# A change to a kernel

A Trainium2 kernel in Tile. Each change is traced through the code before it is run; then its result is given, and at the end why.

## The inputs

From the reference program:

~~~python
D_MODEL = 1024
BATCH = 1
SEQ = 256
DEPTH = 2
GRID_W = 64
CTX_LEN = 256
HEAD_DIM = 64
DIFF_HEADS = 4
DIFF_V_DIM = 2 * HEAD_DIM
WIN_Q_HEADS = 8
WIN_KV_HEADS = 2
WINDOW = 128
WIN_BLOCK = 128
Q_BLOCK = 128
ROPE_BASE = 10000.0
DIFF_QK_W = DIFF_HEADS * 2 * HEAD_DIM
DIFF_VW = DIFF_HEADS * DIFF_V_DIM
WIN_Q_W = WIN_Q_HEADS * HEAD_DIM
WIN_KV_W = WIN_KV_HEADS * HEAD_DIM
Q_W = DIFF_QK_W + WIN_Q_W
KV_W = DIFF_QK_W + DIFF_VW + 2 * WIN_KV_W
ATTN_PROJ_W = Q_W + KV_W
MIX_W = DIFF_VW + WIN_Q_W
HYENA_ORDER = 2
SHORT_CONV = 3
FILTER_EMB = 33
FILTER_HID = 64
FILTER_OUT_SCALE = 0.05
DECAY_TARGET = 1e-2
FAST_DECAY_PCT = 0.3
SLOW_DECAY_PCT = 1.5
N_EXPERTS = 16
N_GROUPS = 4
EXPERTS_PER_GROUP = N_EXPERTS // N_GROUPS
TOP_K = 2
EXPERT_FF = 1024
MOE_BLOCK = 128
LN_EPS = 1e-5
DEEPNORM_ALPHA = (2 * DEPTH) ** 0.25
DEEPNORM_BETA = (8 * DEPTH) ** -0.25
NEG_INF = -1e30
kernel_name = 'hybrid_diffattn_wingqa_hyena_groupmoe'
~~~

The reference program's inputs, by name, type and shape:

~~~text
x: float32 [1, 256, 1024]
c: float32 [1, 1024]
ctx: float32 [1, 256, 1024]
c_ctx: float32 [1024]
mod_w: float32 [2, 1024, 6144]
mod_b: float32 [2, 6144]
ln_g: float32 [2, 2, 1024]
ln_b: float32 [2, 2, 1024]
attn_w_in: float32 [1, 1024, 2304]
attn_lambda: float32 [1, 4, 64]
attn_subln_g: float32 [1, 128]
attn_sink: float32 [1, 8]
attn_w_out: float32 [1, 1024, 1024]
hy_w_in: float32 [1, 1024, 3072]
hy_conv_w: float32 [1, 3, 3072]
hy_conv_b: float32 [1, 3072]
hy_ffn_w_in: float32 [1, 33, 64]
hy_ffn_w_hid: float32 [1, 2, 64, 64]
hy_ffn_b: float32 [1, 3, 64]
hy_sin_freq: float32 [1, 3, 64]
hy_ffn_w_out: float32 [1, 64, 4096]
hy_skip: float32 [1, 2, 1024]
hy_w_out: float32 [1, 1024, 1024]
router_w: float32 [1024, 16]
router_bias: float32 [16]
exp_w_gate: float32 [2, 16, 1024, 1024]
exp_w_up: float32 [2, 16, 1024, 1024]
exp_w_down: float32 [2, 16, 1024, 1024]
~~~

## The kernel

This version passes the check below. Parts that the changes do not touch are left out, as marked.

~~~python
import math
from contextlib import ExitStack
import concourse.bass as bass
import concourse.tile as tile
from concourse import mybir
F32 = mybir.dt.float32
F32R = mybir.dt.float32r
BF16 = mybir.dt.bfloat16
I32 = mybir.dt.int32
AF = mybir.ActivationFunctionType
ALU = mybir.AluOpType
AX = mybir.AxisListType
ET = mybir.EngineType
PSUM = bass.MemoryType.PSUM
DRAM = bass.MemoryType.DRAM
N, D, NE, FF = 256, 1024, 16, 1024
KC = D // 128
ALPHA = 4 ** 0.25
EPS = 1e-5
LAM_INIT = 0.8 - 0.6 * math.exp(0.0)
NEG = -1e30
BIG = 1e30
PAD = -3e38
RING = 12
MORE = [4, 5]
DENSE = 2
ORDER = [2, 3, 4, 5, 6, 7, 8, 9, 10, 11, 12, 13]
# ... lines 28 to 38 stand in the diff
FQ = 256
IOTAS = [32, 64]
MAGIC = 12582912.0
C_HI = 6.28125
C_LO = 2 * math.pi - 6.28125
PI_F = 3.1415925
OI = 0
OIO = 128
OKEY = OIO + 128 * len(IOTAS)
OI16 = OKEY + 16
OCAP = OI16 + 16
BKEEP = OCAP + 16
# ... lines 51 to 54 left out
def emit(tc, I, O):
# ... lines 56 to 58 left out
    with es:
        cp = es.enter_context(tc.tile_pool(name="cp", bufs=1))
# ... lines 61 to 66 left out
        def abank(i=None):
            if i is None:
                i = bturn[0]
                bturn[0] = (i + 1) % 6
            return accp.tile([128, 512], F32, name=f"acc{i}", tag=f"acc{i}")
# ... lines 72 to 77 left out
        slots = {"turn": RING - 1, "more": 0}
# ... lines 79 to 98 left out
        def load(src, shape, slot=None):
# ... lines 100 to 134 left out
        xs = cp.tile([128, 2, D], F32, name="xs")
        rw = cp.tile([128, KC, NE], F32, name="rw")
        rb = cp.tile([128, NE], F32, name="rb")
# ... lines 138 to 150 left out
        def setup(ip):
# ... lines 152 to 155 left out
            act.dma_start(out=xs, in_=I["x"].rearrange("o (t p) d -> p (o t) d", p=128))
# ... lines 157 to 174 left out
            pool.dma_start(out=rb, in_=I["router_bias"][None, :].to_broadcast([128, NE]))
# ... lines 176 to 204 left out
        def mod_vec(l, v):
# ... lines 206 to 220 left out
            def done():
                if v % 2 == 0:
                    sums[l] = abank()
# ... lines 224 to 231 left out
        def mod_fin(l, s, bank):
            mr = md.tile([128, 512], F32, name="mr", tag="mr")
            evac(mr, bank, "v")
# ... lines 235 to 254 left out
        def mod_first():
            for h in range(2):
                bank = abank()
                for i in range(4):
# ... lines 259 to 262 left out
                    for k in range(2):
                        for v in range(2):
                            j = 2 * k + v
                            pe.matmul(bank[32 * j:32 * j + 32, :], cz[:, 2 * i + k, :], w[:, k, v], start=(i == 0), stop=(i == 3),
                                      tile_position=(0, 32 * j))
                mr = md.tile([128, 512], F32, name="mr", tag="mr")
                evac(mr, bank, "v")
# ... lines 270 to 287 left out
        def ln_stats(r, e=0):
            st = sm.tile([128, 2, 6], F32, name="st")
            for hf in range(2):
                dve.bn_stats(st[:, hf, :], r[:, 512 * hf:512 * hf + 512])
# ... lines 292 to 298 left out
        def ln_core(r, xn, e=0, halves=1):
            mv, rs = ln_stats(r, e)
            w_ = D // halves
            for h in range(halves):
                s_ = slice(w_ * h, w_ * h + w_)
                dve.tensor_scalar(out=xn[:, s_], in0=r[:, s_], scalar1=mv[:, 0:1], scalar2=rs, op0=ALU.subtract, op1=ALU.mult)
        def transpose_affine(dstT, xn, sc, sh, t, bank=mbank):
            for c0 in range(0, KC, 4):
                tb = bank()
# ... lines 308 to 316 left out
            return a_.ins, d_.ins
# ... lines 318 to 325 left out
        def stage_h2():
            return hp.tile([128, 2, D], F32, name="h2", tag="h2")
        def mixer_tail(l, stage, mixT, wout, R):
            g1b = mod_bc(stage, l, 0, "g1b", sp)
            early = expert_loads(l, 0, most=MORE[l], new=True)
# ... lines 331 to 333 left out
            h2 = stage_h2()
            lg = abank()
            rws = stage.tile([128, KC, 32], F32, name="rws", tag="rws")
            dve.memset(rws, 0.0)
            dve.tensor_tensor(out=rws[:, :, 0:16], in0=rw, in1=ca[:, :, None].to_broadcast([128, KC, NE]), op=ALU.mult)
# ... lines 339 to 343 left out
            def project(t, banks, kh):
                for kc, hf in kh:
                    m = pe.matmul(banks[hf], mixT[:, kc, 128 * t:128 * t + 128], wout[kc // 2][:, kc % 2, 512 * hf:512 * hf + 512],
                                  start=(kc == 0), stop=(kc == KC - 1))
                return m.ins
            def normalize(t, banks):
                r = rr_[t]
                for hf in range(2):
                    s_ = slice(512 * hf, 512 * hf + 512)
                    dve.tensor_tensor(out=r[:, s_], in0=banks[hf], in1=g1b[:, s_], op=ALU.mult)
                    dve.scalar_tensor_tensor(out=r[:, s_], in0=xs[:, t, s_], scalar=ALPHA, in1=r[:, s_],
                                             op0=ALU.mult, op1=ALU.add)
                ln_core(r, h2[:, t, :], halves=2)
            def logits(t, engs):
                for c0 in range(0, KC, 4):
                    tb = mbank()
                    for dc in range(c0, c0 + 4):
                        pe.transpose(tb[:, 128 * (dc - c0):128 * (dc - c0) + 128], h2[:, t, 128 * dc:128 * dc + 128], ident)
# ... lines 362 to 370 left out
            prj = [[abank(), abank()] for _ in range(2)]
            project(0, prj[0], [(kc, hf) for kc in range(KC) for hf in range(2)])
            normalize(0, prj[0])
            m = project(1, prj[1], [(kc, hf) for hf in range(2) for kc in range(KC)])
            with tc.issue_after(m):
# ... lines 376 to 380 left out
            first = expert_loads(l, 0, have=early)
# ... lines 382 to 391 left out
            R["h2T"] = xnT
# ... lines 393 to 434 left out
            ws = rp.tile([128, 2], F32, name="r_ws", tag="r_ws", bufs=1)
            dve.scalar_tensor_tensor(out=R["sort"][:, 0], in0=rk[:, 32:48], scalar=16.0, in1=keyc, op0=ALU.mult, op1=ALU.add)
            dve.tensor_tensor(out=R["rank"], in0=rk[:, 0:32].rearrange("p (t e) -> p t e", t=2), in1=off, op=ALU.add)
            def weights():
                for t in range(2):
                    dve.scalar_tensor_tensor(out=sc[:, t, :], in0=e_[:, t, :], scalar=rsum[:, t:t + 1], in1=M[:, t, :], op0=ALU.mult, op1=ALU.mult)
                dve.tensor_reduce(out=ws, in_=sc, axis=AX.X, op=ALU.add)
                dve.reciprocal(ws, ws)
                dve.tensor_tensor(out=R["wt"], in0=sc, in1=ws[:, :, None].to_broadcast([128, 2, 16]), op=ALU.mult)
            def permute(mp):
                key, key2, srt = (R["sort"][:, i] for i in range(3))
# ... lines 446 to 448 left out
                ki = R["ints"][:, 2]
                dve.tensor_copy(ki, srt)
                dve.tensor_scalar(out=R["ints"][:, 0], in0=ki, scalar1=4, scalar2=511, op0=ALU.arith_shift_right, op1=ALU.bitwise_and)
                dve.tensor_scalar(out=R["ints"][:, 1], in0=ki, scalar1=15, scalar2=15, op0=ALU.bitwise_and, op1=ALU.bitwise_xor)
                dve.tensor_copy(key, R["ints"][:, 0])
                dve.tensor_tensor(out=key2, in0=key, in1=capc, op=ALU.is_gt)
                dve.tensor_reduce(out=key[:, 0:1], in_=key2, axis=AX.X, op=ALU.max)
                dve.tensor_copy(R["ints"][:, 3], key2)
                dve.tensor_copy(R["ints"][:, 2], key)
                dve.tensor_scalar(out=key2, in0=R["ints"][:, 0], scalar1=key[:, 0:1], scalar2=None, op0=ALU.add)
                dve.tensor_copy(R["ints"][:, 4], key2)
                big, Q = (mp.tile([128, 512], F32, name="s_B", tag=f"{t_}", bufs=1)[:, :n_] for t_, n_ in (("ac", 512), ("yb", 256)))
                big = big.rearrange("p (a b c) -> p a b c", a=2, b=16)
                Q = Q.rearrange("p (b c) -> p b c", b=16)
                num = mp.tile([128, 16], F32, name="s_num", tag="s_num", bufs=1)
                dve.tensor_copy(num, R["ints"][:, 1])
                dve.tensor_tensor(out=Q, in0=num[:, :, None].to_broadcast([128, 16, 16]), in1=i16[:, None, :].to_broadcast([128, 16, 16]),
                                  op=ALU.is_equal)
                for nm in ("rank", "wt"):
                    dve.tensor_tensor(out=big, in0=R[nm][:, :, None, :].to_broadcast([128, 2, 16, 16]),
                                      in1=Q[:, None].to_broadcast([128, 2, 16, 16]), op=ALU.mult)
                    dve.tensor_reduce(out=R[nm + "P"], in_=big, axis=AX.X, op=ALU.add)
            R["permute"], R["weights"] = permute, weights
            return h2, first
        def expert_of(l, nm, idx):
            return I[nm][l, idx] if isinstance(idx, int) else I[nm][l, bass.ds(idx, 1)].rearrange("o k f -> (o k) f")
        def expert_loads(l, idx, have=(), most=12, new=False):
            def src(nm, i):
                return expert_of(l, nm, idx)[256 * i:256 * i + 256, :].rearrange("(k p) f -> p k f", p=128)
            order = [(nm, i) for i in range(4) for nm in ("exp_w_gate", "exp_w_up")] + [("exp_w_down", i) for i in range(4)]
            ts = list(have)
            for nm, i in order[len(ts):]:
                ts.append(load(src(nm, i), [2, 1024], slot=len(ts) if new else None))
                if len(ts) == most:
                    break
            return ts
        class Expert:
            def __init__(self, mp, S, tab, h2, mod, g2):
                self.S, self.G, self.nn, self.mp, self.tab, self.h2, self.g2 = S, 128 // S, D * S // 128, mp, tab, h2, g2
                self.nb, self.mod = self.nn // 128, mod
                self.bank, self.mis = [abank(i) for i in range(6)], [mbank(i) for i in range(2)]
            def t(self, shape, name, bufs=1):
                return self.mp.tile(shape, F32, name=name, tag=name, bufs=bufs)
            def pick(self, between=None):
                S, nn = self.S, self.nn
                rank, wt = self.tab
                Pu, self.Pw = self.t([128, 2, 64], "Pu"), self.t([128, 2, 128], "Pw", 2)
                for t in range(2):
                    dve.tensor_scalar(out=Pu[:, t, 0:S], in0=iot[S][:, 0:S], scalar1=rank[:, t], scalar2=None, op0=ALU.is_equal)
                if between:
                    between()
                gb = self.mis[0]
                for t in range(2):
                    for j in range(self.G):
                        pe.matmul(gb[S * j:S * j + S, 0:nn], Pu[:, t, 0:S], self.h2[:, t, nn * j:nn * j + nn],
                                  start=(t == 0), stop=(t == 1), tile_position=(0, S * j))
                for t in range(2):
                    dve.tensor_scalar(out=self.Pw[:, t, :], in0=iot[S], scalar1=rank[:, t], scalar2=wt[:, t],
                                      op0=ALU.is_equal, op1=ALU.mult)
                self.xg = self.t([128, 512], "xg")
                evac(self.xg[:, 0:nn], gb[:, 0:nn], "a")
            def turn_in(self):
                S, nn, nb = self.S, self.nn, self.nb
                tb = self.mis[1]
                for b in range(nb):
                    pe.transpose(tb[:, 128 * b:128 * b + 128], self.xg[:, 128 * b:128 * b + 128], ident)
                self.xe = self.t([128, 512], "xe")[:, 0:KC * S].rearrange("p (k s) -> p k s", s=S)
                v = self.xe.rearrange("p (j b) s -> p b j s", b=nb)
                sc, sh = (m.rearrange("p (j b) -> p b j", b=nb)[:, :, :, None].to_broadcast([128, nb, self.G, S]) for m in self.mod)
                dve.tensor_tensor(out=v, in0=tb[:, 0:nn].rearrange("p (b j s) -> p b j s", b=nb, s=S), in1=sc, op=ALU.mult)
                return dve.tensor_tensor(out=v, in0=v, in1=sh, op=ALU.add).ins
            def weights_in(self):
                tb = self.mis[0]
                for t in range(2):
                    pe.transpose(tb[:, 128 * t:128 * t + 128], self.Pw[:, t, :], ident)
                self.PT = self.t([128, N], "PT", 2)
                evac(self.PT, tb[:, 0:N], "v")
            def up(self):
                S, nn, A = self.S, self.nn, self.bank[0:2]
                for kc in range(KC):
                    for m in range(2):
                        w = self.w[kc // 2 * 2 + m][:, kc % 2, :]
                        for j in range(self.G):
                            pe.matmul(A[m][S * j:S * j + S, 0:nn], self.xe[:, kc, :], w[:, nn * j:nn * j + nn],
                                      tile_position=(0, S * j), start=(kc == 0), stop=(kc == KC - 1))
                self.ac = self.t([128, 512], "ac")[:, 0:nn]
                act.activation(self.ac, A[0][:, 0:nn], AF.Silu)
                dve.tensor_tensor(out=self.ac, in0=self.ac, in1=A[1][:, 0:nn], op=ALU.mult)
            def turn_mid(self):
                nb, tb = self.nb, self.bank[0]
                for b in range(nb):
                    pe.transpose(tb[:, 128 * b:128 * b + 128], self.ac[:, 128 * b:128 * b + 128], ident)
                self.aT = self.t([128, 4, 128], "aT")
                evac(self.aT[:, 0:nb], tb[:, 0:self.nn].rearrange("p (a b) -> p a b", b=128), "a")
            def down(self):
                S, G, nn, nb, y = self.S, self.G, self.nn, self.nb, self.bank[2]
                for kc in range(KC):
                    w = self.w[8 + kc // 2][:, kc % 2, :]
                    lhs = self.aT[:, kc % nb, S * (kc // nb):S * (kc // nb) + S]
                    for q in range(G):
                        pe.matmul(y[S * q:S * q + S, 0:nn], lhs, w[:, nn * q:nn * q + nn], tile_position=(0, S * q),
                                  start=(kc == 0), stop=(kc == KC - 1))
                self.yb = self.t([128, 512], "yb")
                g2b, g2r = self.g2
                if S == 32:
                    dve.tensor_tensor(out=self.yb[:, 0:nn], in0=y[:, 0:nn], in1=g2r, op=ALU.mult)
                else:
                    for q in range(G):
                        r = slice(S * q, S * q + S)
                        dve.tensor_tensor(out=self.yb[r, 0:nn], in0=y[r, 0:nn], in1=g2b[r, nn * q:nn * q + nn], op=ALU.mult)
            def back(self):
                S, G, nn = self.S, self.G, self.nn
                ob = [self.bank[i] for i in (4, 5, 3, 2)]
                for t in range(2):
                    for q in range(G):
                        r = slice(S * q, S * q + S)
                        o = ob[q][:, nn * t:nn * t + nn] if S == 32 else ob[2 * t + q]
                        pe.matmul(o, self.PT[r, 128 * t:128 * t + 128], self.yb[r, 0:nn], start=True, stop=True, tile_position=(S * q, 0))
                for q in range(4):
                    if S == 32:
                        x_, o = xs[:, :, nn * q:nn * q + nn], ob[q].rearrange("p (t n) -> p t n", t=2)
                    else:
                        x_, o = xs[:, q // 2, nn * (q % 2):nn * (q % 2) + nn], ob[q]
                    dve.tensor_tensor(out=x_, in0=x_, in1=o, op=ALU.add)
        def dense_loads(l, ix, half, down):
            if down:
                w = expert_of(l, "exp_w_down", ix)
                return [load(w[512 * half + 256 * i:512 * half + 256 * i + 256, :].rearrange("(k p) f -> p k f", p=128), [2, 1024]) for i in range(2)]
            ws = [expert_of(l, nm, ix) for nm in ("exp_w_gate", "exp_w_up")]
            return [[load(w[512 * i:512 * i + 512, 512 * half:512 * half + 512].rearrange("(k p) f -> p k f", p=128), [4, 512]) for i in range(2)]
                    for w in ws]
        def dense_up(mp, bank, ws, h2T):
            hid = mp.tile([128, 4, N], F32, name="hid", tag="hid", bufs=1)
            for fb in range(4):
                b = bank[4 + fb % 2]
                for m in range(2):
                    for kc in range(KC):
                        pe.matmul(b[:, N * m:N * m + N], ws[m][kc // 4][:, kc % 4, 128 * fb:128 * fb + 128], h2T[:, kc, :],
                                  start=(kc == 0), stop=(kc == KC - 1))
                act.activation(hid[:, fb, :], b[:, 0:N], AF.Silu)
                dve.tensor_tensor(out=hid[:, fb, :], in0=hid[:, fb, :], in1=b[:, N:2 * N], op=ALU.mult)
            return hid
        def dense_down(mp, bank, ws, hid, wt, g2b):
            for hf in range(2):
                s_ = slice(512 * hf, 512 * hf + 512)
                for t in range(2):
                    b = bank[4 + t]
                    for fb in range(4):
                        pe.matmul(b, hid[:, fb, 128 * t:128 * t + 128], ws[fb // 2][:, fb % 2, s_], start=(fb == 0), stop=(fb == 3))
                    o = mp.tile([128, 512], F32, name="do", tag="do", bufs=2)
                    dve.scalar_tensor_tensor(out=o, in0=b, scalar=wt[:, t], in1=g2b[:, s_], op0=ALU.mult, op1=ALU.mult)
                    dve.tensor_tensor(out=xs[:, t, s_], in0=xs[:, t, s_], in1=o, op=ALU.add)
        ENG = [ET.PE, ET.Activation, ET.DVE, ET.Pool, ET.SP]
        def moe(l, h2, R, first, filler):
            with tc.tile_pool(name=f"mp{l}", bufs=2, reuse_waits="tile") as mp:
                g2b = mod_bc(mp, l, 1, "g2b", pool)
                g2r = mp.tile([128, 256], F32, name="g2r", tag="g2r", bufs=1)
                for q in range(4):
                    pool.dma_start(out=g2r[32 * q:32 * q + 32, :], in_=mdram[l, 1].rearrange("a b -> (a b)")[None, 256 * q:256 * q + 256].to_broadcast([32, 256]))
                h2T, ints = R["h2T"], R["ints"]
                def place(p):
                    return p if p < 2 else ORDER[p - 2] + 2
                def expert(p):
                    i = place(p)
                    tab = (R["rank"][:, :, 0:1], R["wt"][:, :, 0:1]) if p == 0 else (R["rankP"][:, :, i:i + 1], R["wtP"][:, :, i:i + 1])
                    return Expert(mp, SLOTS[i], tab, h2, (fold[:, l, 0], fold[:, l, 1]), (g2b, g2r))
                def number(row, i, engines, top):
                    return nc.values_load(ints[0:1, row, i:i + 1], engines=engines, min_val=0, max_val=top)
                lng = row_bc(mp, I["ln_g"][l, 0:1, :], "hid", pool)
                lnb = [mp.tile([128, 512], F32, name="do", tag="do", bufs=2) for _ in range(2)]
                for hf in range(2):
                    pool.dma_start(out=lnb[hf], in_=I["ln_b"][l, 0:1, 512 * hf:512 * hf + 512].to_broadcast([128, 512]))
                E = expert(0)
                E.pick(R["weights"])
# ... lines 623 to 665 stand in the diff
                        E.w = expert_loads(l, number(1, place(p), [ET.SP], NE - 1))
                        E.pick()
                        E.turn_in()
                        E.up()
                        E.weights_in()
                        E.turn_mid()
                        E.down()
                        E.back()
                        if p + 1 < NPOS:
                            rare(p + 1)
                        else:
                            with tc.If(number(2, 0, ENG, 1) > 0):
                                beyond()
                def beyond():
                    cap = mp.tile([128, 16], F32, name="cap", tag="cap", bufs=1)
                    dve.tensor_copy(cap, capc)
                    bank = [abank(i) for i in range(6)]
                    with tc.For_i(0, NE):
                        with tc.If(number(3, 0, ENG, 1) > 0):
                            ix = number(1, 0, [ET.SP], NE - 1)
                            wl = mp.tile([128, 2, 1], F32, name="wl", tag="wl", bufs=1)
                            for t in range(2):
                                dve.scalar_tensor_tensor(out=wl[:, t, :], in0=R["rankP"][:, t, 0:1], scalar=cap[:, 0:1], in1=R["wtP"][:, t, 0:1],
                                                         op0=ALU.is_ge, op1=ALU.mult)
                            for half in range(2):
                                hd = dense_up(mp, bank, dense_loads(l, ix, half, 0), h2T)
                                dense_down(mp, bank, dense_loads(l, ix, half, 1), hd, wl, g2b)
                        mv_ = mp.tile([128, 6, 16], F32, name="mv_", tag="mv_", bufs=1)
                        ni = mp.tile([128, 5, 16], I32, name="ni", tag="ni", bufs=1)
                        dve.tensor_copy(ni, ints)
                        dve.tensor_copy(ints[:, :, 0:15], ni[:, :, 1:16])
                        for i, nm in enumerate(("rankP", "wtP")):
                            dve.tensor_copy(mv_[:, 2 * i:2 * i + 2], R[nm])
# ... lines 699 to 705 stand in the diff
                        ln_core(xs[:, t, :], xs[:, t, :], 1)
        hp = es.enter_context(tc.tile_pool(name="hp", bufs=1))
        def hm(shape, nm):
            return hp.tile(shape, F32, name=nm, tag="h2")
        rp = es.enter_context(tc.tile_pool(name="rp", bufs=1))
        def routing_tables():
            r = {nm: rp.tile([128, 2, 16], F32, name=nm, tag=nm, bufs=2) for nm in ("rank", "wt", "rankP", "wtP")}
            r["sort"] = rp.tile([128, 3, 16], F32, name="sort", tag="sort")
            r["ints"] = rp.tile([128, 5, 16], I32, name="ints", tag="ints", bufs=2)
            return r
        R = routing_tables()
        mixT = hm([128, KC, N], "mixT")
        with tc.tile_pool(name="s0", bufs=1) as s0:
# ... lines 719 to 725 left out
            for dc in range(KC):
                tb = mbank()
                for t in range(4):
                    src = xs[:, t, :] if t < 2 else ctx3[:, t - 2, :]
# ... lines 730 to 732 left out
            for h in mod_first():
                dcs = slice(4 * h, 4 * h + 4)
# ... lines 735 to 747 left out
            def tmp(nm="tmp"):
# ... lines 749 to 760 left out
            def proj(c0, width, toks, fin):
                st = {}
                def piece(t):
# ... lines 764 to 768 left out
                    bank = abank()
                    for kc in range(KC):
                        pe.matmul(bank[:, 0:width], hT[:, kc, 128 * t:128 * t + 128], st["w"][kc // per][:, kc % per, :],
                                  start=(kc == 0), stop=(kc == KC - 1))
                    fin(t, bank)
                return [lambda t=t: piece(t) for t in toks]
            def fin_ka(t, bank):
                o = tmp()
                if t < 2:
                    do_rope(o.rearrange("p (h g d) -> p h g d", d=64, g=2), bank.rearrange("p (h g d) -> p h g d", d=64, g=2), t, 8)
                else:
                    evac(o, bank, "a")
# ... lines 781 to 784 left out
            def fin_q(dst, pair):
                def fin(t, bank):
                    o = s0.tile([128, 4, 3, 64], F32, name="zq", tag="zq")
                    pool.memset(o[:, :, 1, :], 0.0)
                    do_rope(o[:, :, 0::2, :], pair(bank), t, 8)
                    for half in range(2):
                        tb = mbank()
                        for b in range(4):
                            src = o[:, b].rearrange("p c d -> p (c d)")[:, 64 * half:64 * half + 128]
                            pe.transpose(tb[:, 128 * b:128 * b + 128], src, ident)
                        evac(dst(half)[:, :, 128 * t:128 * t + 128], tb.rearrange("p (a b) -> p a b", a=4), "a")
# ... lines 796 to 798 left out
            def fin_va(t, bank):
                evac(va[:, t, :], bank, "a")
            def fin_kw(t, bank):
                o = tmp()[:, 0:128]
                v4 = lambda x_: x_.rearrange("p (a g d) -> p a g d", g=2, d=64)
                if t < 2:
                    do_rope(v4(o), v4(bank[:, 0:128]), t, 2)
                else:
                    evac(o, bank[:, 0:128], "a")
# ... lines 808 to 810 left out
                evac(vw[:, t, :], bank[:, 128:256], "a")
# ... lines 812 to 819 left out
            def diff_scores(h, qc):
                mx = sm.tile([128, 2], F32, name="mx")
                sums = sm.tile([128, 2], F32, name="sums")
                bk = [abank(), abank()]
# ... lines 824 to 844 left out
            def win_scores(hp_, qc):
# ... lines 846 to 848 left out
                bk = [abank(), abank()]
# ... lines 850 to 893 left out
            kb = [abank() for _ in range(4)]
# ... lines 895 to 943 left out
        if True:
            wo = out_weights(I["attn_w_out"][0])
            rmore = more_ring(0)
            with tc.tile_pool(name="s0b", bufs=1, reuse_waits="tile") as s0b:
                h2, first = mixer_tail(0, s0b, mixT, wo, R)
# ... lines 949 to 951 left out
        def filt_mlp():
# ... lines 953 to 966 left out
            hid = zT
            kdim = 33
            for a in range(3):
                b = mbank()
                w = hfi if a == 0 else hfh[:, a - 1, :]
                pe.matmul(b[0:64, 0:N], w, hid[0:kdim, :], start=True, stop=True)
# ... lines 973 to 982 left out
                hid, kdim = h, 64
# ... lines 984 to 987 left out
            fl_state["hs"] = hs
        def spec_loads(o, q):
            c0 = FQ * q
            fwo = fp.tile([128, FQ], F32, name="fwo", tag="fwo")
            fov = I["hy_ffn_w_out"][0].rearrange("k (a o c) -> a k o c", a=2, o=2)
            for a in range(2):
                pool.dma_start(out=fwo[64 * a:64 * a + 64, :], in_=fov[a, :, o, c0:c0 + FQ])
            if o == 0:
                fl_state["dec"] = fp.tile([128, 2, FQ], F32, name="dec", tag="dec")
                pool.dma_start(out=fl_state["dec"], in_=I["cst_decay"][:, c0:c0 + FQ].rearrange("(t p) c -> p t c", p=128))
            skr = fp.tile([1, FQ], F32, name="skr", tag="skr")
            pool.dma_start(out=skr, in_=I["hy_skip"][:, o, c0:c0 + FQ])
            fl_state["in"] = fwo, fl_state["dec"], skr
        def filt_spec(o, q):
            hs, FF = fl_state["hs"], fl_state["FF"]
            c0 = FQ * q
            fwo, dec, skr = fl_state["in"]
            PM = fp.tile([128, 2, 2, FQ], F32, name="PM", tag="PM")
            for t in range(2):
                b = abank()
                for a in range(2):
                    pe.matmul(b[:, FQ * a:FQ * a + FQ], hs[:, a, 128 * t:128 * t + 128], fwo, start=True, stop=True)
                dve.tensor_tensor(out=PM[:, t], in0=b[:, 0:2 * FQ].rearrange("p (a c) -> p a c", a=2),
                                  in1=dec[:, t, None, :].to_broadcast([128, 2, FQ]), op=ALU.mult)
            dve.tensor_tensor(out=PM[0:1, 0, 0, :], in0=PM[0:1, 0, 0, :], in1=skr, op=ALU.add)
            sg = fp.tile([128, 4, FQ], F32, name="stg", tag="stg")
            for c in range(4):
                b = abank()
                for t in range(2):
                    pe.matmul(b[:, 0:FQ], FF[:, t, c, :], PM[:, t, c % 2, :], start=(t == 0), stop=(t == 1))
                evac(sg[:, c, :], b[:, 0:FQ], "v")
            pool.dma_start(out=spec[o, :, :, c0:c0 + FQ].rearrange("j p c -> p j c"), in_=sg)
        oq = [(o, q) for q in range(D // FQ) for o in range(2)]
        def filler(p):
            if p == 0:
                filt_mlp()
                spec_loads(*oq[0])
            for i in [i for i, p_ in enumerate(FILL) if p_ == p]:
                filt_spec(*oq[i])
                if i + 1 < len(oq):
                    spec_loads(*oq[i + 1])
        def win_tile(s, i, slot=None):
            return load(wi[512 * i:512 * i + 512, 512 * s:512 * s + 512].rearrange("(k p) n -> p k n", p=128), [4, 512], slot=slot)
# ... lines 1031 to 1037 stand in the diff
            hTh = hm([128, KC, N], "hTh")
            with tc.tile_pool(name="s1a", bufs=1) as sa:
                x1T = sa.tile([128, 2, D], F32, name="x1T")
                vT = sa.tile([128, 2, D], F32, name="vT")
                scr = {nm: sa.tile([128, 2, 512], F32, name=nm) for nm in ("ed", "su", "ms", "md")}
                hT = sa.tile([128, KC, N], F32, name="hT1", tag="hT1")
# ... lines 1044 to 1050 stand in the diff
                    wsp[s] = [[wtile().rearrange("p (k n) -> p k n", k=4) for _ in range(2)] for w in ws]
                    for i in range(2):
                        for k in range(0, 4, 2):
                            split(ws[i][:, k:k + 2], wsp[s][i][1][:, k:k + 2], wsp[s][i][0][:, k:k + 2], pool if (i, k) in WPOOL[s] else dve)
                win_loads(0)
                for t in range(2):
                    last = transpose_affine(hT, xs, fold1[:, 0], fold1[:, 1], t, abank if t else mbank)
                with tc.issue_after(last[0]), tc.issue_after(last[1]):
                    for t in range(2):
                        split(hT[:, :, 128 * t:128 * t + 128], hTh[:, :, 128 * t:128 * t + 128], hTl[:, :, 128 * t:128 * t + 128])
                    win_loads(1)
                gb = sa.tile([128, 2, D], F32, name="gb", tag="Y", bufs=2)
                for a, nm in enumerate(("ln_g", "ln_b")):
                    pool.dma_start(out=gb[:, a], in_=I[nm][0, 1:2, :].to_broadcast([128, D]))
# ... lines 1065 to 1069 left out
                def win(s):
                    for cc in range(4):
                        ch = 4 * s + cc
                        b = abank()
# ... lines 1074 to 1080 left out
                        act.activation(u, b[:, 0:N], AF.Identity, bias=ccol[:, 72 + ch:73 + ch], scale=ccol[:, 24 + ch:25 + ch])
                        dve.scalar_tensor_tensor(out=u[:, 1:N], in0=b[:, 0:N - 1], scalar=ccol[:, ch:ch + 1], in1=u[:, 1:N],
                                                 op0=ALU.mult, op1=ALU.add)
                        dve.scalar_tensor_tensor(out=u[:, 0:N - 1], in0=b[:, 1:N], scalar=ccol[:, 48 + ch:49 + ch], in1=u[:, 0:N - 1],
                                                 op0=ALU.mult, op1=ALU.add)
                        if s < 4:
                            tb = mbank()
                            for t in range(2):
                                pe.transpose(tb[:, 128 * t:128 * t + 128], u[:, t::2], ident)
                            dst = vT if s < 2 else x1T
                            c1 = 128 * (ch % 8)
# ... lines 1092 to 1097 stand in the diff
                    for c in range(2):
                        be, bg = abank(), abank()
                        pe.matmul(be, FW[:, c, :], src[:, 0, s_], start=True, stop=True)
                        pe.matmul(bg, FW[:, 2 + c, :], src[:, 1, s_], start=True, stop=True)
                        act.activation(ed[:, c], be, AF.Copy)
                        dve.tensor_tensor(out=su[:, c], in0=bg, in1=ed[:, c], op=ALU.add)
                        dve.tensor_tensor(out=ed[:, c], in0=ed[:, c], in1=bg, op=ALU.subtract)
                    prods = []
                    eng = dve
                    for nm, v, H in (("ms", su, sp_[0]), ("md", ed, sp_[1])):
                        sh = [128, 2, 512]
                        m = scr[nm]
                        eng.tensor_tensor(out=m, in0=v, in1=H[:, 0:1, s_].to_broadcast(sh), op=ALU.mult)
                        eng.tensor_tensor(out=v, in0=v, in1=H[:, 1:2, s_].to_broadcast(sh), op=ALU.mult)
                        eng.tensor_tensor(out=m[:, 0], in0=m[:, 0], in1=v[:, 1], op=ALU.subtract)
                        eng.tensor_tensor(out=m[:, 1], in0=m[:, 1], in1=v[:, 0], op=ALU.add)
# ... lines 1114 to 1120 stand in the diff
                    for t in range(2):
                        b = abank()
                        for c in range(2):
                            pe.matmul(b, IW[:, 2 * t + c, :], Y[:, t, c, :], start=(c == 0), stop=(c == 1))
                        dve.tensor_tensor(out=vT[:, t, s_], in0=b, in1=x1T[:, t, s_], op=ALU.mult)
                def inv2(Y, s):
                    for cc in range(4):
                        b = abank()
                        for t in range(2):
                            for c in range(2):
                                pe.matmul(b[:, 128 * t:128 * t + 128], Y[:, t, c, 128 * cc:128 * cc + 128], IW[:, 2 * t + c, :],
                                          start=(c == 0), stop=(c == 1))
                        ch = 4 * s + cc
                        eo = lambda a: a[:, ch, :].rearrange("p (j t) -> p t j", t=2)
                        dve.tensor_tensor(out=eo(z2T), in0=b[:, 0:N].rearrange("p (t j) -> p t j", t=2), in1=eo(x2c), op=ALU.mult)
                win(0)
                sp0 = spec_load(0)
# ... lines 1138 to 1146 stand in the diff
                inv1(A0, 0)
                sp1 = spec_load(1)
                win_loads(4)
                win(3)
                inv1(A1, 1)
                B0 = fwd(vT, sp1, 0)
                win_loads(5)
                hTl2 = sa.tile([128, KC, N], F32, name="hTl2", tag="hT1")
                act.activation(r_(hTl2[:, :, :]), hTl, AF.Copy)
                x2c = sa.tile([128, KC, N], F32, name="x2c", tag="x2c")
# ... lines 1157 to 1165 left out
            with tc.tile_pool(name="s1b", bufs=1, reuse_waits="tile") as s1b:
                h2, first = mixer_tail(1, s1b, z2T, wo, R)
        gp = es.enter_context(tc.tile_pool(name="gp", bufs=1, reuse_waits="tile", side="right"))
        gbf = gp.tile([128, 2, D], F32, name="gbf")
        for a, nm in enumerate(("ln_g", "ln_b")):
            pool.dma_start(out=gbf[:, a], in_=I[nm][1, 1:2, :].to_broadcast([128, D]))
        moe(1, h2, R, first, None)
        ov = O["out"].rearrange("o (t p) d -> p (o t) d", p=128)
        st = [ln_stats(xs[:, t, :], 1) for t in range(2)]
        for t in range(2):
            mv, rs = st[t]
            for hf in range(2):
                s_ = slice(512 * hf, 512 * hf + 512)
                dve.scalar_tensor_tensor(out=xs[:, t, s_], in0=xs[:, t, s_], scalar=mv[:, 0:1], in1=gbf[:, 0, s_], op0=ALU.subtract, op1=ALU.mult)
                dve.scalar_tensor_tensor(out=xs[:, t, s_], in0=xs[:, t, s_], scalar=rs, in1=gbf[:, 1, s_], op0=ALU.mult, op1=ALU.add)
                if t:
                    (act if hf else sp).dma_start(out=ov[:, t, s_], in_=xs[:, t, s_])
            if t == 0:
                sp.dma_start(out=ov[:, t, :], in_=xs[:, t, :])
# ... lines 1185 to 1222 left out
def kernel(**inputs):
# ... lines 1224 to 1227 left out
    arrays, I = {}, {}
    every = {k: np.ascontiguousarray(inputs[k]) for k in _INS}
    every.update(constants())
    for name, a in every.items():
        arrays[f"in_{name}"] = a
        I[name] = nc.dram_tensor(f"in_{name}", a.shape, mybir.dt.from_np(a.dtype), kind="ExternalInput").ap()
# ... lines 1234 to 1238 left out
~~~

## The check

Each version is built for the chip and then run in the instruction-level simulator with its race detector on. The run must end, and the outputs must be finite and agree with the reference within bounds. A version can fail by a data race, a semaphore race, a deadlock, NaN or inf, wrong values, a read of memory that it has not written, or a refusal by the build. The simulator fills memory that was never written with NaN and refuses most reads of bytes that still belong to an earlier tile. Tile gives a tile its slot at its first write; tiles of one tag take their slots in the order in which the code first writes them, while other ready work may be reordered; a deadlock over slots is found when the kernel is built.

## Change 1, to the kernel above

~~~diff
--- before.py
+++ after.py
@@ -28,11 +28,12 @@
 NPOS = 2 + len(ORDER)
 SLOTS = [32, 32, 256, 256, 64, 64] + [32] * 10
 PIECES = {1 + i: (i // 4, i // 2 % 2, i % 2) for i in range(4 * DENSE)}
-FILL = [0, 8, 9, 9, 10, 10, 11, 11]
+FILL = [0, 0, 4, 6, 8, 8, 9, 9]
 MODS = (12, 34)
 MLAG = 2
 RLAG = 3
-RARE = 12
+RARE = 10
+NEST = 8
 NAHEAD = 1
 WPOOL = [[]] * 6
 WSPLIT = [1, 2, 3, 4, 5]
@@ -623,43 +624,6 @@
                 with tc.issue_after(E.turn_in()):
                     R["permute"](mp)
                 second = expert_loads(l, 1, most=MORE[l])
-                hid, last = {}, None
-                for p in range(RARE):
-                    if p == 0:
-                        E.w = first
-                    else:
-                        ix = number(1, place(p), [ET.SP], NE - 1) if p > 1 else 1
-                        E.w = expert_loads(l, ix, have=second if p == 1 else (), most=8)
-                        if p in PIECES:
-                            r, half, down = PIECES[p]
-                            dw = dense_loads(l, number(1, 2 + r, [ET.SP], NE - 1), half, down)
-                        E.w = expert_loads(l, ix, have=E.w)
-                    E.up()
-                    if last:
-                        last.back()
-                    nxt = expert(p + 1) if p + 1 < RARE else None
-                    if nxt:
-                        nxt.pick()
-                    if p == 0:
-                        for t in range(2):
-                            dve.tensor_tensor(out=xs[:, t, :], in0=h2[:, t, :], in1=lng, op=ALU.mult)
-                            for hf in range(2):
-                                s_ = slice(512 * hf, 512 * hf + 512)
-                                dve.tensor_tensor(out=xs[:, t, s_], in0=xs[:, t, s_], in1=lnb[hf], op=ALU.add)
-                    E.turn_mid()
-                    if p in PIECES:
-                        if down:
-                            dense_down(mp, E.bank, dw, hid[r], R["wtP"][:, :, 2 + r:3 + r], g2b)
-                        else:
-                            hid[r] = dense_up(mp, E.bank, dw, h2T)
-                    if filler:
-                        filler(p)
-                    if nxt:
-                        nxt.turn_in()
-                    E.weights_in()
-                    E.down()
-                    E, last = nxt, E
-                last.back()
                 def rare(p):
                     with tc.If(number(4, place(p), ENG, N + 1) > 0):
                         E = expert(p)
@@ -699,7 +663,50 @@
                             dve.tensor_copy(R[nm][:, :, 0:15], mv_[:, 2 * i:2 * i + 2, 1:16])
                         dve.tensor_copy(mv_[:, 4], cap)
                         dve.tensor_copy(cap[:, 0:15], mv_[:, 4, 1:16])
-                rare(RARE)
+                hid, last = {}, None
+                for p in range(RARE):
+                    if p == NEST:
+                        last.back()
+                        last = None
+                        rare(RARE)
+                        E = expert(p)
+                        E.pick()
+                        E.turn_in()
+                    if p == 0:
+                        E.w = first
+                    else:
+                        ix = number(1, place(p), [ET.SP], NE - 1) if p > 1 else 1
+                        E.w = expert_loads(l, ix, have=second if p == 1 else (), most=8)
+                        if p in PIECES:
+                            r, half, down = PIECES[p]
+                            dw = dense_loads(l, number(1, 2 + r, [ET.SP], NE - 1), half, down)
+                        E.w = expert_loads(l, ix, have=E.w)
+                    E.up()
+                    if last:
+                        last.back()
+                    nxt = expert(p + 1) if p + 1 < RARE and p + 1 != NEST else None
+                    if nxt:
+                        nxt.pick()
+                    if p == 0:
+                        for t in range(2):
+                            dve.tensor_tensor(out=xs[:, t, :], in0=h2[:, t, :], in1=lng, op=ALU.mult)
+                            for hf in range(2):
+                                s_ = slice(512 * hf, 512 * hf + 512)
+                                dve.tensor_tensor(out=xs[:, t, s_], in0=xs[:, t, s_], in1=lnb[hf], op=ALU.add)
+                    E.turn_mid()
+                    if p in PIECES:
+                        if down:
+                            dense_down(mp, E.bank, dw, hid[r], R["wtP"][:, :, 2 + r:3 + r], g2b)
+                        else:
+                            hid[r] = dense_up(mp, E.bank, dw, h2T)
+                    if filler:
+                        filler(p)
+                    if nxt:
+                        nxt.turn_in()
+                    E.weights_in()
+                    E.down()
+                    E, last = nxt, E
+                last.back()
                 act.activation(dumm, epsc[:, 0:1], AF.Sqrt)
                 if l == 0:
                     for t in range(2):
@@ -1031,7 +1038,7 @@
         with tc.tile_pool(name="fp", bufs=1, reuse_waits="tile", side="right") as fp:
             wi = I["hy_w_in"][0]
             moe(0, h2, R, first, filler)
-            ws0 = [win_tile(0, i, -1) for i in range(NAHEAD)]
+            ws0 = [win_tile(j // 2, j % 2, -1) for j in range(NAHEAD)]
         less_ring(rmore)
         R = routing_tables()
         if True:
@@ -1044,7 +1051,7 @@
                 hTl = sa.tile([128, KC, N], F32, name="hTl", tag="x2c")
                 wsp = {}
                 def win_loads(s):
-                    ws = [win_tile(s, i) if s or i >= NAHEAD else ws0[i] for i in range(2)]
+                    ws = [ws0[j] if j < NAHEAD else win_tile(s, j % 2) for j in (2 * s, 2 * s + 1)]
                     if s not in WSPLIT:
                         wsp[s] = [(w, w) for w in ws]
                         return
@@ -1092,6 +1099,7 @@
                             evac(dst[:, :, c1:c1 + 128], tb[:, 0:N].rearrange("p (a b) -> p a b", a=2), "a")
                 def spec_load(o):
                     return [load(spec[o, 2 * i:2 * i + 2].rearrange("a p c -> p a c"), [2, 1024]) for i in range(2)]
+                st_ = {}
                 def fwd(src, sp_, s):
                     s_ = slice(512 * s, 512 * s + 512)
                     ed, su = scr["ed"], scr["su"]
@@ -1114,7 +1122,8 @@
                         prods.append(m)
                     Y = sa.tile([128, 2, 2, 512], F32, name="Y", tag="Y", bufs=2)
                     for c, op in enumerate((ALU.add, ALU.subtract)):
-                        dve.tensor_tensor(out=Y[:, c], in0=prods[0], in1=prods[1], op=op)
+                        m = dve.tensor_tensor(out=Y[:, c], in0=prods[0], in1=prods[1], op=op)
+                    st_["last"] = m.ins
                     return Y
                 def inv1(Y, s):
                     s_ = slice(512 * s, 512 * s + 512)
@@ -1138,9 +1147,10 @@
                 win_loads(2)
                 win(1)
                 A0 = fwd(vT, sp0, 0)
-                for t in range(2):
-                    dve.tensor_tensor(out=xs[:, t, :], in0=xs[:, t, :], in1=gb[:, 0], op=ALU.mult)
-                    dve.tensor_tensor(out=xs[:, t, :], in0=xs[:, t, :], in1=gb[:, 1], op=ALU.add)
+                with tc.issue_after(st_["last"]):
+                    for t in range(2):
+                        dve.tensor_tensor(out=xs[:, t, :], in0=xs[:, t, :], in1=gb[:, 0], op=ALU.mult)
+                        dve.tensor_tensor(out=xs[:, t, :], in0=xs[:, t, :], in1=gb[:, 1], op=ALU.add)
                 win_loads(3)
                 win(2)
                 A1 = fwd(vT, sp0, 1)
~~~

### Trace

1. The diff, hunk by hunk.
 a. Constants: `FILL` moves filter work to p = 0, 0, 4, 6, 8, 8, 9, 9. `RARE` goes 12 to 10, and `NEST = 8` is new.
 b. In `moe`, the main loop over p moves below the definitions of `rare` and `beyond`. Touched, among others: tags of pool `mp` (`hid`, `do`, `Pu`, `Pw`, `xg`, `xe`, `ac`, `aT`, `yb`, `PT`), banks `acc0..5` and `mis0..1`, the load ring, `xs`, `ints`, `rankP`, `wtP`.
 c. `rare(RARE)` leaves the end of `moe` and is emitted at the top of p == 8, between `last.back()` and a new `expert(p)`, `pick`, `turn_in`.
 d. `nxt` becomes None when p + 1 is 8.
 e. `ws0` and `win_loads` are reindexed by j.
 f. `fwd` stores the last subtract in `st_["last"]`, and the layer norm scale on `xs` is queued after it.

2. Constants. `NPOS` = 2 + 12 = 14. The main loop runs p = 0..9 and `rare` nests p = 10, 11, 12, 13, then `beyond`. `place(10)` = `ORDER[8] + 2` = 12 and `place(13)` = 15, inside the 16 columns and the 16 entries of `SLOTS` (6 + 10). Places 10 and 11 belong to p = 8 and 9, so every position is emitted once.

3. Filler. The largest entry of `FILL` is 9 and the loop ends at 9, so all eight `filt_spec` calls are emitted. At p = 0: `filt_mlp`, `spec_loads(0,0)`, `filt_spec(0,0)`, `spec_loads(1,0)`, `filt_spec(1,0)`, `spec_loads(0,1)`. Each `filt_spec` takes the `fl_state["in"]` set just before it, and `dec` is rewritten only at o == 0, after both readers of the previous q. With one buffer per tag, each old tile's last reader is emitted before the next tile's write. This closes.

4. The handover of `E` and `last`. At p = 7, `p + 1 != NEST` is false, so `nxt` is None and the end sets `E, last = None, E`. At p = 8 `last.back()` runs for position 7, `last` becomes None, and a fresh `E` gets `pick` and `turn_in` before `E.up()`. At p = 9 `last` is position 8, and the final `last.back()` serves position 9. No position is added to `xs` twice and none is lost.

5. `win_loads`. With `NAHEAD` = 1, `ws0` holds one tile, `win_tile(0, 0, -1)`. For s = 0, j runs over 0 and 1: `ws0[0]`, then `win_tile(0, 1)`. For s = 5, j is 10 and 11, both fresh loads with indices 0 and 1. These are the same tiles as before.

6. `st_["last"]`. It is assigned in `fwd`, and `A0 = fwd(vT, sp0, 0)` runs before `tc.issue_after(st_["last"])`. Both the stored subtract and the four `xs` operations are on `dve`, and the added edge points from an earlier emitted instruction to later ones. Neither depends backwards on the other, so this closes.

7. Which tiles are live across the new place of `rare`? `PIECES = {1 + i: (i // 4, i // 2 % 2, i % 2)}` over i = 0..7:
 p = 1 (0,0,up), 2 (0,0,down), 3 (0,1,up), 4 (0,1,down), 5 (1,0,up), 6 (1,0,down), 7 (1,1,up), 8 (1,1,down).
 At p = 7, `hid[r] = dense_up(mp, E.bank, dw, h2T)` writes `hid[1]`. Its reader is at p = 8: `dense_down(mp, E.bank, dw, hid[r], R["wtP"][:, :, 2 + r:3 + r], g2b)`. That call stands after `E.turn_mid()`, hence after the block at the top of p == 8.

8. Does anything inside `rare` need the slot of `hid`? `rare(13)` ends in `beyond()`, which calls `hd = dense_up(mp, bank, dense_loads(l, ix, half, 0), h2T)`. `dense_up` begins with `hid = mp.tile([128, 4, N], F32, name="hid", tag="hid", bufs=1)`: one slot. The tiles of that tag are written in code order: the p = 7 tile, then the two in `beyond`. The p = 7 tile is released only after all its accessors, and the `dense_down` of p = 8 is one of them.

9. Could the scheduler put that `dense_down` ahead of the conditional block, freeing the slot? `beyond` writes `R["wtP"]` with `dve.tensor_copy(R[nm][:, :, 0:15], mv_[:, 2 * i:2 * i + 2, 1:16])`; the later `dense_down` reads `wtP` column 3 as its scalar, which is a read after that write. It also reads and writes `xs`, which `back()` and `dense_down` inside the conditionals update. So it must follow the block. An If block is scheduled as one unit besides, so nothing from outside can be slipped into its middle.

10. The cycle: the first write of `beyond`'s `hid` waits for the release of `hid[1]`. That release waits for the p = 8 `dense_down`, and the `dense_down` waits for the block holding that first write. Whether the run would ever enter `beyond` does not matter, since slots are assigned when the code is built.

11. Did the old order have it? There `rare(12)` came after the loop, with `hid[1]`'s last reader already emitted at p = 8. In the new order with p = 2, 4 and 6 there is also no trouble, because each down piece precedes the next up piece. Only the up at 7 and down at 8 straddle `NEST`.

12. A second place: `beyond` shifts `ints`, `rankP` and `wtP` by one column in each of 16 trips, leaving every column equal to column 15. Positions 8 and 9, and the p = 8 `dense_down`, then read columns 10, 11 and 3. Were `beyond` taken, the values would be wrong. That depends on an expert exceeding its capacity in the data, and it can only be met at run time.

13. Other tags: `do` with two buffers has its users finished inside each `dense_down`, and `Pw`, `PT`, `xg`, `yb` of position 7 end at `last.back()` before the block. The banks of position 7 end there too.

14. Weighing: the slot cycle on `hid` is certain on every schedule and arises already in layer 0 at build time. The shifted tables are data dependent and later. The forecast is a deadlock over the single `hid` slot, found when the kernel is built.

Verdict before the run: it deadlocks (chance of passing: 5 in 100).

### Result

The version deadlocked.

~~~text
DeadlockException: Deadlock detected!
Tile fwo_5157 (needed by I-5158, InstDMACopy from kernel.py::1001) is waiting for a slot of tag 'fwo' (without tag= or offset=, a tile's tag is its name) of pool 'fp' (bufs=1); all of that tag's slots are held by fwo_3526.
Tile skr_5160 (needed by I-5161, InstDMACopy from kernel.py::1006) is waiting for a slot of tag 'skr' (without tag= or offset=, a tile's tag is its name) of pool 'fp' (bufs=1); all of that tag's slots are held by skr_3531.
Tile dec_5193 (needed by I-5194, InstDMACopy from kernel.py::1004) is waiting for a slot of tag 'dec' (without tag= or offset=, a tile's tag is its name) of pool 'fp' (bufs=1); all of that tag's slots are held by dec_3529.
Tile hid_4701 (needed by I-3848, BassTileConditionalBlock from kernel.py::628) is waiting for a slot of tag 'hid' (without tag= or offset=, a tile's tag is its name) of pool 'mp0' (bufs=1); all of that tag's slots are held by hid_3711.
If the tiles on a line above must be live at the same time, raise bufs= for their tag or give some of them another tag.
  line 1245, in kernel: with tile.TileContext(nc) as tc:
~~~

## Trying a fix

Step 10 found it: `hid_3711` is the tile written at p = 7, and `hid_4701`, needed by block I-3848 at line 628, is `beyond`'s. The `fwo`, `skr` and `dec` lines likely follow from filter work queued behind that block. Step 12's shifted tables need mending too.

~~~diff
--- before.py
+++ after.py
@@ -34,5 +34,5 @@
 RLAG = 3
 RARE = 10
-NEST = 8
+NEST = 9
 NAHEAD = 1
 WPOOL = [[]] * 6
@@ -659,7 +659,9 @@
                         dve.tensor_copy(ni, ints)
                         dve.tensor_copy(ints[:, :, 0:15], ni[:, :, 1:16])
+                        dve.tensor_copy(ints[:, :, 15:16], ni[:, :, 0:1])
                         for i, nm in enumerate(("rankP", "wtP")):
                             dve.tensor_copy(mv_[:, 2 * i:2 * i + 2], R[nm])
                             dve.tensor_copy(R[nm][:, :, 0:15], mv_[:, 2 * i:2 * i + 2, 1:16])
+                            dve.tensor_copy(R[nm][:, :, 15:16], mv_[:, 2 * i:2 * i + 2, 0:1])
                         dve.tensor_copy(mv_[:, 4], cap)
                         dve.tensor_copy(cap[:, 0:15], mv_[:, 4, 1:16])
~~~

With `NEST = 9` the last `dense_down` piece, at p = 8, is emitted before the block, so no `hid` tile is live across it. Position 9 still follows the block. Sixteen rotations restore `ints`, `rankP` and `wtP` for it. No tile or space is added. The remaining risk is a second slot cycle through the left-out ring code or the filter tiles live across the block; both look unlikely. Chance of passing: 84 in 100.

The patched version deadlocked.

~~~text
DeadlockException: Deadlock detected!
Tile dec_4074 (needed by I-4075, InstDMACopy from kernel.py::1006) is waiting for a slot of tag 'dec' (without tag= or offset=, a tile's tag is its name) of pool 'fp' (bufs=1); all of that tag's slots are held by dec_3529.
Tile skr_4076 (needed by I-4077, InstDMACopy from kernel.py::1008) is waiting for a slot of tag 'skr' (without tag= or offset=, a tile's tag is its name) of pool 'fp' (bufs=1); all of that tag's slots are held by skr_4041.
Tile acc4_4029 (needed by I-4030, InstMatmult from kernel.py::1026) is waiting for a slot of tag 'acc4' (without tag= or offset=, a tile's tag is its name) of pool 'accp' (bufs=1); all of that tag's slots are held by acc4_3711.
[cut]
~~~

### A second try, on top of the first

The `hid` cycle is gone; a cycle over banks, which it hid, now shows. The printed part is cut, but the counting leads to p = 8. `acc4_3711` is bank 4 of `expert(8)`, written by `dense_down` and freed only after `back`. `acc4_4029` is c = 2 of `filt_spec(*oq[4])`: six `abank()` calls each, turn back at 0. That matmul reads `PM`, so the second `filt_spec` of p = 8 cannot get its `PM`, nor write its `acc3` tile. `down` first writes `expert(8)`'s bank 2 after that `filt_spec`'s `acc2` tile in code order, and so waits, and `back` needs the `yb` that `down` makes. `FILL` 8, 8 beside a piece did it; the old doubled entries stood at 9 to 11, past `PIECES`. Position 9 has no piece, so its banks 2 to 5 are first written after the filler: the second entry belongs there.

~~~diff
--- before.py
+++ after.py
@@ -29,5 +29,5 @@
 SLOTS = [32, 32, 256, 256, 64, 64] + [32] * 10
 PIECES = {1 + i: (i // 4, i // 2 % 2, i % 2) for i in range(4 * DENSE)}
-FILL = [0, 0, 4, 6, 8, 8, 9, 9]
+FILL = [0, 0, 4, 6, 8, 9, 9, 9]
 MODS = (12, 34)
 MLAG = 2
~~~

At p = 8 one `filt_spec` remains: its `acc2` and `acc3` tiles are c = 0 and c = 1 and need no `acc4`, so `down` and `back` can run and free bank 4. The entries at 4 and 6 have the same single shape. All eight calls are still emitted. New are three calls at p = 9, and filter tiles loaded at p = 8 stay live across the block, which uses none of their tags. A further hidden fault in or after the block is the main risk. Chance of passing: 83 in 100.

The patched version passed the check.

The run confirms that no slot cycle is left and that the values agree; the patched version was not run on a chip. It cures both faults for the check. Position 9 alone now follows the block, and one `filt_spec` moves to p = 9. "turn back at 0" rests on left-out lines, and the bank 2 leg was recounted, not printed. The added rotation copies were not tested alone, so they are not proven.

## Why change 1 failed

The trace found the first cycle. It rests on one `hid` slot, first writes in code order, and a conditional block scheduled as one unit. Before the change, `rare(RARE)` stood after the whole loop, so every reader of `hid` was emitted first.

The runs point to a second cycle. Tiles of one `acc` tag are also first written in code order. At a p in `PIECES`, `E.bank[4]` is written before the filler and held until `back`, while `E.bank[2]` is first written in `down`, after the filler's tiles of that tag, and `back` needs the `yb` that `down` makes. One `filt_spec` fits between; a second one needs the first one's `PM` slot, which waits for the held bank.

Before the change, p = 8 had one filler entry, and the doubled entries stood where no piece runs. `NEST = 9` alone therefore mends only the first cycle.

On a chip. The build stops while the instructions are being ordered, so no program exists and nothing reaches a chip.

The trace in hindsight. The forecast was right about the deadlock. Steps 7 to 10 decided it and hold.

Step 13 is false in a detail: "`do` with two buffers has its users finished inside each `dense_down`". The two `lnb` tiles also carry tag `do` and are read at p = 0, still before the block.

Step 3 follows the tags of pool `fp` only. It leaves out the `acc` banks that `filt_spec` shares with the experts, and the second fault lies there, so its "This closes" is false for the filter work as a whole.

No result tests step 12, where the shift leaves every column a copy of column 15. In the patched version, copies into column 15 make 16 trips a full rotation of `ints`, `rankP` and `wtP`.

To carry over. When a conditional block is moved into the middle of a loop, list the tiles written before it and read after it, and check whether anything nested in the block, however rarely taken, needs a slot of a tag whose slots those tiles fill. When other work is moved between iterations as well, check its slots against every tile held there, the shared PSUM banks included.
